# A change to a kernel

A Trainium2 kernel in Tile. Each change is traced through the code before it is run; then its result is given, and at the end why.

## The inputs

From the reference program:

~~~python
D_MODEL = 2048
BATCH = 1
SEQ = 256
DEPTH = 2
N_A_LAYERS = DEPTH // 2
N_B_LAYERS = DEPTH - N_A_LAYERS
EPS = 1e-6
GLA_HEADS = 4
GLA_KEY_DIM = D_MODEL // 2
GLA_VAL_DIM = D_MODEL
GLA_HEAD_K = GLA_KEY_DIM // GLA_HEADS
GLA_HEAD_V = GLA_VAL_DIM // GLA_HEADS
GLA_GATE_RANK = 16
GLA_GATE_NORMALIZER = 16.0
GLA_CHUNK = 64
MOBA_HEADS = 16
MOBA_HEAD_DIM = D_MODEL // MOBA_HEADS
MOBA_BLOCK = 256
MOBA_TOPK = 3
MOBA_Q_CHUNK = 32
REL_BUCKETS = 32
REL_MAX_DISTANCE = 128
FFN_HIDDEN = ((8 * D_MODEL // 3 + 255) // 256) * 256
CONV_WIDTH = 3
kernel_name = "yoco_gla_moba_convffn_t5bias"
_drawn_inputs = setup_inputs
def setup_inputs(seed: int = 0) -> dict:
    key = jax.random.key(seed)
    ks = jax.random.split(key, 21)
    f32 = jnp.float32
    def nrm(k, shape, scale):
        return jax.random.normal(k, shape, f32) * scale
    def gain(k, shape):
        return 1.0 + 0.02 * jax.random.normal(k, shape, f32)
    D, KD, VD, R = D_MODEL, GLA_KEY_DIM, GLA_VAL_DIM, GLA_GATE_RANK
    HD = MOBA_HEADS * MOBA_HEAD_DIM
    F = FFN_HIDDEN
    return {
        "x": nrm(ks[0], (BATCH, SEQ, D), 1.0),
        "gla_norm": gain(ks[1], (N_A_LAYERS, D)),
        "gla_w_in": nrm(ks[2], (N_A_LAYERS, D, 2 * KD + 2 * VD), D ** -0.5),
        "gla_gk_w1": nrm(ks[3], (N_A_LAYERS, D, R), D ** -0.5),
        "gla_gk_w2": nrm(ks[4], (N_A_LAYERS, R, KD), R ** -0.5),
        "gla_gk_b": nrm(ks[5], (N_A_LAYERS, KD), 0.1),
        "gla_o_norm": gain(ks[6], (N_A_LAYERS, GLA_HEAD_V)),
        "gla_w_out": nrm(ks[7], (N_A_LAYERS, VD, D), VD ** -0.5),
        "kv_norm": gain(ks[8], (D,)),
        "kv_w": nrm(ks[9], (D, 2 * HD), D ** -0.5),
        "k_norm_w": gain(ks[10], (MOBA_HEAD_DIM,)),
        "moba_norm": gain(ks[11], (N_B_LAYERS, D)),
        "moba_w_q": nrm(ks[12], (N_B_LAYERS, D, HD), D ** -0.5),
        "moba_q_norm": gain(ks[13], (N_B_LAYERS, MOBA_HEAD_DIM)),
        "moba_w_out": nrm(ks[14], (N_B_LAYERS, HD, D), HD ** -0.5),
        "rel_bias": nrm(ks[15], (REL_BUCKETS, MOBA_HEADS), 0.2),
        "ffn_norm": gain(ks[16], (DEPTH, D)),
        "ffn_w_up": nrm(ks[17], (DEPTH, D, 2 * F), D ** -0.5),
        "ffn_conv_w": nrm(ks[18], (DEPTH, CONV_WIDTH, 2 * F), CONV_WIDTH ** -0.5),
        "ffn_conv_b": nrm(ks[19], (DEPTH, 2 * F), 0.02),
        "ffn_w_down": nrm(ks[20], (DEPTH, F, D), F ** -0.5),
    }
def setup_inputs(seed=0):
    import zlib
    import numpy as np
    out = dict(_drawn_inputs(seed))
    spreads = {}
    factors = {'gla_o_norm': 4.389,
     'kv_norm': 8.0,
     'k_norm_w': 8.0,
     'moba_norm': 8.0,
     'moba_q_norm': 8.0,
     'ffn_norm': 3.051,
     'ffn_conv_b': 3.02,
     'rel_bias': 3.101}
    for name, (base, spread) in spreads.items():
        noise = np.random.default_rng([zlib.crc32(name.encode()), seed]).standard_normal(out[name].shape)
        drawn = base * np.exp(spread * noise) if base else spread * noise
        out[name] = __import__('jax').numpy.asarray(drawn.astype(out[name].dtype))
    for name, factor in factors.items():
        out[name] = (out[name] * factor).astype(out[name].dtype)
    return out
~~~

## The kernel

This version passes the check below. Parts that the changes do not touch are left out, as marked.

~~~python
import math
from contextlib import ExitStack, nullcontext
import concourse.bass as bass
import concourse.tile as tile
from concourse import mybir
from concourse._compat import with_exitstack
F32 = mybir.dt.float32
F32R = mybir.dt.float32r
I32 = mybir.dt.int32
AF = mybir.ActivationFunctionType
OP = mybir.AluOpType
AX = mybir.AxisListType
PSUM = bass.MemoryType.PSUM
DRAM = bass.MemoryType.DRAM
D = 2048
S = 256
KT = D // 128
NP = KT // 2
KD = 1024
VD = 2048
GH = 4
HV = VD // GH
MH = 16
F = 5632
FT = F // 128
EPS = 1e-6
NEG = -3.0e38
C_GN, C_KVN, C_MN, C_FN, C_ON, C_KN, C_QN, C_CW = 0, 16, 32, 48, 80, 84, 85, 86
C_CB = C_CW + 2 * 3 * 2 * FT
NC_COLS = C_CB + 2 * 2 * FT
def _order(text):
    words = text.replace("|", " ").split()
    return [(int(k.rstrip("+")), k.endswith("+")) for k in words], len(text.split("|")[1].split())
EARLY = (1, 3, 5, 7, 9, 11, 13)
ORDERS = {
    "go": [_order("0 1+ 2 3+ 4 | 5 6 7"), _order("0 2 1+ 3+ 4 | 5 6 7")],
    "dn0": [_order("0 2 4 6 8 1+ 10 3+ 12 5+ 14 7+ 16 9+ 17 11+ 13+ 18 15+ | 19 20 21"),
            _order("0 2 4 1+ 6 3+ 8 5+ 10 7+ 12 9+ 14 11+ 13+ 16 15+ 18 17+ 19 | 20 21")],
    "mo": [_order("0 2 1+ 3+ 4 | 5 6 7"), _order("0 2 1+ 3+ 4 | 5 6 7")],
    "dn1": [_order("0 2 4 6 8 1+ 10 3+ 12 5+ 14 7+ 16 9+ 17 11+ 13+ 18 15+ | 19 20 21"),
            _order("0 1+ 2 3+ 4 5+ 6 7+ 8 9+ 10 11+ 12 13+ 14 15+ 16 17+ 18+ | 19 20 21")],
    "k": [_order("0 1+ 2 3+ 4+ | 5 6 7")],
    "mq": [_order("0 1 2+ 3 4 | 5 6 7")],
    "up": [_order("0 1 2 3+ 4 5+ | 6 7")] + [_order("0 1 2 3+ 4 | 5 6 7")] * 4,
    "g": [_order("0 2 5 1+ 3+ 4+ | 6 7")],
}
DIRECT = ("k", "mq", "g", "up")
BLOCKS = (0, 4, 8, 12, 16)
GROUPS = [j for j in range(FT // 2) if j not in BLOCKS and j - 1 not in BLOCKS]
TURNS = ((0, (1, 2)), (0, (1, 2)), (1, (0, 1)), (1, (0, 1)), (1, (1, 2)), (1, (1, 2)))
class WeightStream:
    AHEAD = 2
    def __init__(self, tc, raw, parts):
        self.tc, self.nc, self.raw, self.parts = tc, tc.nc, raw, parts
        self.chunks, self.halves = [], []
        self.tiles, self.split = {}, {}
        self.n_dma = self.n_split = 0
        self.cuts, self.lead, self.deep, self.free = {}, {}, set(), set()
        self.sums, self.slot, self.first = {}, None, []
        self.latest = []
    def add(self, w, g, cols):
        for c0 in range(0, cols, 2048):
            n = min(2048, cols - c0)
            for o in range(0, n, 1024):
                self.halves.append((len(self.chunks), o, "plain"))
            self.chunks.append((w, g, c0, n))
    def add_quads(self, w, g, order, deep, free):
        first = len(self.halves)
        for i, (_, seven) in enumerate(order[0]):
            c = len(self.chunks)
            self.halves += ([(c, 0, "b11"), (c, 1024, "wide"), (c, 0, "t13"), (c, 0, "t24")] if seven else
                            [(c, 0, "wide"), (c, 1024, "wide")])
            self.chunks.append((w, g, 2048 * i, 2048))
        if deep:
            self.deep.update(range(first, len(self.halves)))
        if free:
            self.free.update(range(first, len(self.halves)))
    def _dma(self, upto):
        while self.n_dma < min(upto, len(self.chunks)):
            w, g, c0, n = self.chunks[self.n_dma]
            t = self.raw.tile([128, 2048], F32, name="wraw")
            for a, b in self.cuts.get(self.n_dma, ((0, n),)):
                rows = w[g, 128 * c0:128 * (c0 + n)].rearrange("(p c) -> p c", p=128)
                self.nc.sync.dma_start(t[:, a:b], rows[:, a:b])
                for job in self.lead.get((self.n_dma, a), ()):
                    job()
            self.tiles[self.n_dma] = t
            self.n_dma += 1
    def _sums(self, c):
        V, src = self.nc.vector, self.tiles[c]
        t13, t24 = (self.slot([128, 1024], F32, k) for k in ("t13", "t24"))
        V.tensor_sub(t13, src[:, 512:1536], src[:, 0:1024])
        V.tensor_add(t24[:, :512], t13[:, 512:], src[:, :512])
        V.tensor_sub(t24[:, 512:], src[:, 1536:], t24[:, :512])
        self.sums[c] = {"t13": t13, "t24": t24}
    def behind(self):
        stack = ExitStack()
        for ins in self.latest:
            stack.enter_context(self.tc.issue_after(ins))
        return stack
    def in_order(self, n, engine):
        return self.tc.issue_after(self.latest[engine]) if n not in self.free and self.latest else nullcontext()
    def prefetch(self, i):
        nc = self.nc
        while self.n_split < len(self.halves):
# ... lines 106 to 109 left out
            self._dma(c + 1)
            for c_, _, kind_ in self.halves[n:n + (5 if n in self.deep else 3)]:
                if kind_ == "b11" and c_ not in self.sums:
                    self._dma(c_ + 1)
                    self._sums(c_)
            src = self.sums[c][kind] if kind in ("t13", "t24") else self.tiles[c][:, o:o + 1024]
            if kind == "b11":
                src = src[:, :512]
            if kind != "plain" and n % 4 == 3 or n in self.deep and n % 2:
                hi, lo = self.slot([128, 1024], F32R, "whi"), self.slot([128, 1024], F32R, "wlo")
            else:
                hi = self.parts.tile([128, 1024], F32R, name="whi")
                lo = self.parts.tile([128, 1024], F32R, name="wlo")
            for a, b in ((0, 512), (512, 1024)) if n < 2 else ((0, src.shape[1]),):
                with self.tc.issue_after(self.first[min(n, 1)]) if n + a else nullcontext():
                    with self.in_order(n, 0):
                        one = nc.scalar.copy(hi[:, a:b], src[:, a:b])
                with self.in_order(n, 1):
                    two = nc.vector.tensor_sub(lo[:, a:b], src[:, a:b], hi[:, a:b].bitcast(F32))
                self.latest = [one.ins, two.ins]
            self.split[n] = (hi, lo)
            self.n_split += 1
            if kind == "t24":
                del self.sums[c]
            if kind == "wide" and o == 1024 or kind == "plain" and (
                    self.n_split == len(self.halves) or self.halves[self.n_split][0] != c):
                del self.tiles[c]
                self._dma(c + 4)
    def get(self, i):
        self.prefetch(i)
        return self.split.pop(i)
@with_exitstack
def trunk(ctx: ExitStack, tc: tile.TileContext, xT, x0g, x_tok, cst, msk, w1p, w2a, w_k, w_qa, w_v2, w_v, w_gs, w_g, w_go,
# ... lines 143 to 145 left out
    V, A, T = nc.vector, nc.scalar, nc.tensor
    keep = ctx.enter_context(tc.tile_pool(name="keep", bufs=1))
    big = ctx.enter_context(tc.tile_pool(name="big", bufs=38))
    raw = ctx.enter_context(tc.tile_pool(name="raw", bufs=3))
    parts = ctx.enter_context(tc.tile_pool(name="parts", bufs=3))
    tmp = ctx.enter_context(tc.tile_pool(name="tmp", bufs=7))
    small = ctx.enter_context(tc.tile_pool(name="small", bufs=2))
    banks = ctx.enter_context(tc.tile_pool(name="banks", bufs=8, space=PSUM))
    dram = ctx.enter_context(tc.tile_pool(name="dram", bufs=1, space=DRAM))
    def slot(shape, dt, name):
        return big.tile(shape, dt, name=name, tag="slot")
    def temp(name, shape=(128, 2, S), dt=F32):
        return tmp.tile(list(shape), dt, name=name, tag="temp")
    def bank(name, shape):
        return banks.tile(list(shape), F32, name=name, tag="bank")
    def accs():
        return [bank(f"acc{t}", (128, 512)) for t in range(2)]
    ws = WeightStream(tc, raw, parts)
    plan = [(w_v2, 1, 16384), (w_v, 2, 8192), (w_k, "k", None), (w_qa, 2, 8192), (w_gs, "g", None), (w_g, 2, 8192), (w_go, "go", None),
            (w_up0s, w_up0, "up"), (w_dn0, "dn0", None),
            (w_mq, (0,), 8192), (w_mqs, "mq", None), (w_mq, (1,), 8192), (w_kk, 4, 8192), (w_kv, 4, 8192), (w_mo, "mo", None),
            (w_up1s, w_up1, "up"), (w_dn1, "dn1", None)]
    for w, groups, cols in plan:
        if cols == "up":
            for J in range(FT // 2):
                if J in BLOCKS:
                    ws.add_quads(w, BLOCKS.index(J), ORDERS["up"][BLOCKS.index(J)], False, False)
                elif J in GROUPS:
                    ws.add(groups, GROUPS.index(J), 8192)
            continue
        if cols is None:
            for g, order in enumerate(ORDERS[groups]):
                ws.add_quads(w, g, order, groups in ("go", "mo"), groups == "mo")
            continue
        for g in range(groups) if isinstance(groups, int) else groups:
            ws.add(w, g, cols)
    ws.slot = slot
    hs = [slot([128, 2, 2, S], F32, f"h{p}") for p in range(NP // 2)]
    h = [hs[p // 2][:, p % 2] for p in range(NP)]
    cs = keep.tile([128, NC_COLS], F32, name="cs")
    mk = keep.tile([128, 256], F32, name="mk")
    ones = keep.tile([128, 128], F32R, name="ones")
    kqw = keep.tile([128, 1], F32, name="kqw")
    mhalf = keep.tile([128, 8], F32, name="mhalf")
# ... lines 190 to 199 left out
    def load_x(p, i=slice(0, 2), queue=nc.sync):
        return queue.dma_start(h[p][:, i], xT[p].rearrange("a (b c) -> a b c", b=2)[:, i])
    begun = A.dma_start(h0[:, 0], x0g)
    with tc.issue_after(begun.ins):
        begun = load_x(0, 1, A)
    with tc.issue_after(begun.ins):
        A.preload_act_table_set("natural_log_exp_and_others")
        load_x(1, queue=A)
    ws.cuts = {0: ((0, 512), (512, 1024), (1024, 2048)), 1: ((0, 1024), (1024, 2048))}
    ws.lead[2, 0] = [lambda: nc.sync.dma_start(cs[:, :C_CW], cst[:, :C_CW])]
    for p, at in ((2, (1, 1024)), (3, (2, 0)), (4, (3, 0)), (5, (4, 0)), (6, (5, 0)), (7, (6, 0))):
        ws.lead.setdefault(at, []).append(lambda p=p: load_x(p))
    w1f = slot([128, KT, 16], F32, "w1f")
    w2s = slot([17, KD], F32, "w2s")
    def load_rest():
        nc.sync.dma_start(w1f.rearrange("a b c -> a (b c)"), w1p)
        nc.sync.dma_start(w2s, w2a)
        nc.sync.dma_start(cs[:, C_CW:], cst[:, C_CW:])
        nc.sync.dma_start(mk, msk)
    def load_rows(c):
        xt.append(slot([128, 2, 512], F32, "xt"))
        nc.sync.dma_start(xt[c], x_tok[:, :, 512 * c:512 * c + 512].rearrange("t p f -> p t f"))
    xt = []
    for c in range(4):
        ws.lead.setdefault((5 + c, 0), []).append(lambda c=c: load_rows(c))
    ws.lead[9, 0] = [load_rest]
    ws._dma(3)
    ident = mk[:, 0:128]
    tri = mk[:, 128:256].bitcast(I32)
    def col(c):
        return gn[:, c - C_GN:c - C_GN + 1] if C_GN <= c < C_GN + KT else cs[:, c:c + 1]
    def make_xw(p, c, name, src):
        x = slot([128, 2, 2 * S], F32R, name)
        for i in range(2):
            n = col(c + 2 * p + i)
            if not ws.first:
                hi = V.tensor_scalar(x[:, i, :S], src[:, i, :], n, None, op0=OP.mult)
            else:
                hi = A.activation(x[:, i, :S], src[:, i, :], AF.Copy, scale=n)
            ws.first.append(hi.ins)
            V.scalar_tensor_tensor(x[:, i, S:], src[:, i, :], n, x[:, i, :S].bitcast(F32),
                                   op0=OP.mult, op1=OP.subtract)
        return x
    def spread_sum(ps, sq):
        halves_ = temp("sum_parts", dt=F32R)
        split(halves_[:, 0], halves_[:, 1], sq)
        for i in range(2):
            T.matmul(ps, ones, halves_[:, i], start=i == 0, stop=i == 1)
    cur = [0]
    later = []
    def after(steps, job):
        later.append((cur[0] + steps, job))
    def step():
        due = [job for at, job in later if at <= cur[0]]
        later[:] = [(at, job) for at, job in later if at > cur[0]]
        for job in due:
            job()
        halves_ = ws.get(cur[0])
        cur[0] += 1
        return halves_
    def gemm_tok(xs, groups=1, evacuate=lambda ps: ps):
        out_ = [accs() for _ in range(groups)]
        for q0 in range(0, KT, 2):
            for ps in out_:
                hi, lo = step()
                for ks in ((0,), (1,)) if cur[0] < 3 and groups > 1 else ((0, 1),):
                    tiles_ = [(q0 + k, t, k * 512) for k in ks for t in range(2)]
                    for x0 in (0, S):
                        for kt, t, c in tiles_:
                            T.matmul(ps[t], xs(kt)[:, x0 + 128 * t:x0 + 128 * t + 128], hi[:, c:c + 512],
                                     start=kt == 0 and x0 == 0, stop=False)
                    for kt, t, c in tiles_:
                        T.matmul(ps[t], xs(kt)[:, 128 * t:128 * t + 128], lo[:, c:c + 512],
                                 start=False, stop=kt == KT - 1)
        got = out_ if groups > 1 else evacuate(out_[0])
        ws.prefetch(cur[0])
        return got
    def behind(job):
        with ws.behind():
            job()
    def combine(k, halves_, into, wait=0):
        (a0, a1), (b0, b1) = halves_
        t = temp("comb", (128, 4, 128))
        V.tensor_add(t[:, 0], a1, b1)
        V.tensor_sub(t[:, 1], t[:, 0], a0)
        V.tensor_sub(t[:, 2], a0, a1)
        V.tensor_sub(t[:, 3], b0, t[:, 1])
        def rounded():
            c = slot([128, 4, 2, 128], F32R, "comb")
            split(c[:, :, 0], c[:, :, 1], t)
            into[k] = c
        if wait:
            after(wait, lambda: behind(rounded))
        else:
            rounded()
    def combine_parts(k, xs, into, wait=0):
        t = temp("whole")
        V.tensor_add(t, xs[k][:, :, :S], xs[k][:, :, S:])
        combine(k, [(t[:, i, :128], t[:, i, 128:]) for i in range(2)], into, wait)
    def combine_late(k, xs, into):
        behind(lambda: combine_parts(k, xs, into, 2))
    def sevens(name):
        return {k for order, _ in ORDERS[name] for k, seven in order if seven}
    def down(name, xs, combos, res, done, jobs, only=None):
        for b, (order, n_tail) in enumerate(ORDERS[name]):
            if only not in (None, b):
                continue
            loaded = (name, b) != ("dn1", 1)
            new = [k for k, seven in order if seven and k not in combos]
            todo = {i: list(js) for i, js in jobs.get(b, {}).items()}
            for k in new:
                at = next(i for i, (k_, _) in enumerate(order) if k_ == k)
                back, make = {"dn": (4, combine_late), "up": (2, combine_late)}.get(name[:2], (2, combine_parts))
                todo.setdefault(max(at - back, 0), []).append(lambda k=k, make=make: make(k, xs, combos))
            p = {}
            left = dict.fromkeys(range(1, 9), 0)
# ... lines 316 to 319 left out
            def prods(*todo, apart=()):
                w = step()
                for n, _, _ in todo:
                    if n not in p:
                        p[n] = bank(f"p{n}", (128, 512))
                turns = [(xi, wi, job) for xi, wi in ((0, 0), (1, 0), (0, 1)) for job in todo]
                if apart:
                    turns.sort(key=lambda turn: apart.index(turn[2][0]))
                for xi, wi, (n, x, f) in turns:
                    left[n] -= 1
                    T.matmul(p[n], x[xi], w[wi][:, 512 * f:512 * f + 512], start=n not in begun, stop=left[n] == 0)
                    begun.add(n)
            def part(k, i, t):
                x = xs[k][:, i, 128 * t:]
                return x[:, :128], x[:, S:S + 128]
            def comb(k, f):
                return combos[k][:, f, 0], combos[k][:, f, 1]
# ... lines 337 to 396 left out
    def rows(xs):
        return lambda kt: xs[kt // 2][:, kt % 2, :]
    def split(dst_hi, dst_lo, src):
        A.copy(dst_hi, src)
        V.tensor_sub(dst_lo, src, dst_hi.bitcast(F32))
    class Norm:
        def __init__(self, c, name, woven=False):
            self.c, self.name, self.is_woven, self.xs = c, name, woven, []
            self.ss = small.tile([128, 2, 4], F32, name="ss_n")
        def operand(self, p, src):
            self.xs.append(make_xw(p, self.c, self.name, src))
        def square(self, t, c, src):
            A.activation(temp("junk", (128, 512)), src, AF.Square, accum_out=self.ss[:, t, c:c + 1])
        def close(self):
            m = small.tile([128, 2], F32, name="m_n")
            self.col = small.tile([128, 2], F32, name="col_n")
            V.tensor_reduce(m, self.ss, axis=AX.X, op=OP.add)
            V.tensor_scalar(m, m, 1.0 / D, EPS, op0=OP.mult, op1=OP.add)
            nc.gpsimd.tensor_tensor(self.col, m, mhalf[:, :2], op=OP.pow)
        def weave(self):
            self.woven = small.tile([128, 2], F32, name="woven_n")
            for t in range(2):
                for i in range(4):
                    q = 2 * (i % 2) + t
                    A.copy(self.woven[32 * i:32 * i + 32, t:t + 1], self.col[32 * q:32 * q + 32, i // 2:i // 2 + 1])
        def spread(self, to):
            d = temp("diag", (128, 2, 128))
            for t in range(2):
                V.tensor_scalar(d[:, t], ident, self.col[:, t:t + 1], None, op0=OP.mult)
            ps = bank("row", (128, S))
            spread_sum(ps, d.rearrange("p a b -> p (a b)"))
            A.copy(to, ps[:to.shape[0]])
# ... lines 429 to 442 left out
    vg = [[slot([128, 2, 512], F32R, f"vg{hd}") for t in range(2)] for hd in range(GH)]
    def split_rows(v, src, scale):
        A.activation(v[:, 0, :], src, AF.Copy, scale=scale)
        V.scalar_tensor_tensor(v[:, 1, :], src, scale, v[:, 0, :].bitcast(F32), op0=OP.mult, op1=OP.subtract)
    def v_out(v, ps, n):
        r0, r1 = (n.col[:, t:t + 1] for t in range(2))
        split_rows(v[0], ps[0], r0)
        A.activation(v[1], ps[1], AF.Copy, scale=r1)
    def mix(out_, v, n, ph, pl, p1):
        vh, vl = v[0][:, 0, n:n + 128], v[0][:, 1, n:n + 128]
        T.matmul(out_, vh, ph, start=True, stop=False)
        T.matmul(out_, vh, pl, start=False, stop=False)
        T.matmul(out_, vl, ph, start=False, stop=False)
        T.matmul(out_[:, 128:], v[1][:, n:n + 128], p1, start=False, stop=True)
    def turned(name, groups, a=4, t=2):
        scratch_ = dram.tile([groups, 4, 32, 4, a * t * 32], F32, name=name)
        def fresh():
            return slot([128, 4, a, t, 32], F32, "z")
        def square(z, src, t):
            V.transpose(z[:, :, :, t].rearrange("p q a c -> p a q c"), src.rearrange("p (a q c) -> p a q c", q=4, c=32))
        def store(g, z):
            nc.gpsimd.dma_start(scratch_[g].rearrange("i r q x -> (i r) (q x)"),
                                z.rearrange("p q a t c -> p (q a t c)"))
        def load(g):
            f = slot([128, 4, a * t * 32], F32, "turned")
            for q in range(4):
                nc.gpsimd.dma_start(f[32 * q:32 * q + 32], scratch_[g][:, :, q].rearrange("i r x -> r i x"))
            return f.rearrange("p i (a t c) -> p a t i c", a=a, t=t)
        def through(g, z, jobs, fetch=2):
            got = {}
            after(1, lambda: store(g, z))
            after(fetch, lambda: got.update(f=load(g)))
            def run(job):
                with ws.behind():
                    job(got["f"])
            for lag, job in jobs:
                after(lag, lambda job=job: run(job))
        return fresh, square, through
    w1s = [slot([128, 8, 128], F32R, f"w1s{i}") for i in range(2)]
# ... lines 482 to 492 left out
    def gate_rank():
        zps = bank("z", (128, 512))
        for kt in range(KT):
            T.matmul(zps, w1s[kt // 8][:, kt % 8, :], xs(kt), start=kt == 0, stop=kt == KT - 1)
        zt, zl = temp("zt", (16, S)), temp("zl", (16, S))
        A.copy(zt, zps[:16, S:])
        A.copy(zl, zps[32:48, :S])
# ... lines 500 to 505 left out
    def gate_logits(hd):
        gp = bank("gk", (128, 2, S))
        for i in range(2):
            T.matmul(gp[:, i, :], w2t[:, (2 * hd + i) * 128:(2 * hd + i + 1) * 128], zst,
                     start=True, stop=True)
        gp = gp.rearrange("p a b -> p (a b)")
        A.activation(la[hd // 2][:, hd % 2], gp, AF.Abs)
        A.activation(ng[hd // 2][:, hd % 2], gp, AF.Relu, scale=-1.0 / 16.0)
    def gate_decay():
        for i in range(2):
            A.activation(la[i], la[i], AF.Exp, scale=-1.0)
        for i in range(2):
            A.activation(la[i], la[i], AF.Ln, bias=1.0)
            V.scalar_tensor_tensor(la[i], la[i], -1.0 / 16.0, ng[i], op0=OP.mult, op1=OP.subtract)
        for hd in range(GH):
            V.tensor_tensor_scan(bt[hd // 2][:, hd % 2], smask, la[hd // 2][:, hd % 2], 0.0, OP.mult, OP.add)
    def gate_split():
        for i in range(2):
            split(w1s[i][:, :, :16], w1s[i][:, :, 32:48], w1f[:, 8 * i:8 * i + 8, :])
        A.copy(w2t[0:17], w2s)
        A.copy(w2t[64:81], w2s)
        V.tensor_sub(w2t[32:49], w2s, w2t[0:17].bitcast(F32))
    def v_gla(hd, ps):
        for t in range(2):
            split_rows(vg[hd][t], ps[t], nrm.col[:, t:t + 1])
    after(18, gate_split)
    after(21, gate_rank)
# ... lines 533 to 539 left out
        after(0, lambda hd=hd, ps=ps: v_gla(hd, ps))
    def chunks(t):
        return t.rearrange("p a (c j) -> p a c j", j=64)
    def tiles(t):
        return t.rearrange("p a (c j) -> p a c j", j=128)
    kie, qq, dec = [], [], []
    def blocks(t):
        return t.rearrange("p (t i c) -> p t i c", t=2, i=4)
    def ordered(name, f, scale):
        w = temp(name)
        for i in range(2):
            A.activation(blocks(w[:, i]), f[:, i], AF.Copy, scale=scale[i] if isinstance(scale, list) else scale)
        return w
    def chunks(t):
        return t.rearrange("p a (c j) -> p a c j", j=64)
    def tiles(t):
        return t.rearrange("p a (c j) -> p a c j", j=128)
    kie, qq, dec = [], [], []
    def keys(hd, f):
        k = ordered("k", f, 1.0)
        b = bcum[hd]
        d = small.tile([128, 2, 4], F32, name="dec", bufs=4)
        last = chunks(b)[:, :, :, 63:64]
        A.activation(d[:, :, :, None], last, AF.Exp)
        ke = slot([128, 2, 2, 2, 128], F32, "kie")
        qk = slot([128, 2, 2 * S], F32, "qq")
        eb = temp("eb")
        A.activation(eb, b, AF.Exp, scale=-1.0)
        V.tensor_mul(ke[:, :, :, 0, :], tiles(k), tiles(eb))
        A.copy(ke[:, :, :, 1, 64:], ke[:, :, :, 0, 64:])
        db = temp("db")
        V.tensor_sub(chunks(db), last.to_broadcast([128, 2, 4, 64]), chunks(b))
        A.activation(db, db, AF.Exp)
        V.tensor_mul(ke[:, :, :, 1, :64], tiles(k)[:, :, :, :64], tiles(db)[:, :, :, :64])
        V.tensor_mul(qk[:, :, 384:448], ke[:, :, 0, 1, :64], d[:, :, 1:2].to_broadcast([128, 2, 64]))
        V.tensor_mul(qk[:, :, 448:512], k[:, :, 64:128], db[:, :, 64:128])
        kie.append(ke)
        qq.append(qk)
        dec.append(d)
    def queries(hd, f):
        q = ordered("q", f, 1.0)
        eb = temp("eb")
        A.activation(eb, bcum[hd], AF.Exp)
        qk = qq[hd]
        V.tensor_mul(qk[:, :, :S], q, eb)
        A.copy(qk[:, :, 256:320], qk[:, :, 128:192])
        V.tensor_mul(qk[:, :, 320:384], qk[:, :, 192:256], dec[hd][:, :, 2:3].to_broadcast([128, 2, 64]))
    def evacuated(ps, scale):
        z = fresh()
        for t in range(2):
            tok = temp("tok", (128, 512))
            A.activation(tok, ps[t], AF.Copy, scale=scale[:, t:t + 1])
            square(z, tok, t)
        return z
    fresh, square, through = turned("keys", 2)
    zs = {}
    def key_rows(t, g, x):
        if t == 0:
            zs[g] = fresh()
        A.activation(x, x, AF.Copy, scale=nrm.col[:, t:t + 1])
        square(zs[g], x, t)
        if t:
            through(g, zs[g], [(8 + i, lambda f, hd=2 * g + i, i=i: keys(hd, f[:, 2 * i:2 * i + 2]))
                               for i in range(2)])
    x_sums = {}
    down("k", nrm.xs, x_sums, None, key_rows, {})
    att = slot([128, 2, 512], F32, "att")
    nc.gpsimd.memset(att, 0.0)
    heads = [{} for _ in range(GH)]
    def gla_scores(hd):
# ... lines 610 to 621 left out
        ar = slot([128, 2, 384], F32R, "attr")
        split(ar[:, 0], ar[:, 1], at[:, 0:384])
        heads[hd]["p"] = ar
    def gla_values(hd):
        p, v = heads[hd].pop("p"), vg[hd]
        o = slot([128, 2, 512], F32, "o")
        ss = small.tile([128, 2], F32, name="ss_o", bufs=4)
        for t, parts_ in enumerate((((0, 0),), ((1, 0), (2, 1)))):
# ... lines 630 to 633 left out
            A.copy(o[:, t, :], op)
            A.activation(temp("junk", (128, 512)), op, AF.Square, accum_out=ss[:, t:t + 1])
        r = small.tile([128, 2], F32, name="r_o", bufs=4)
        V.tensor_scalar(r, ss, 1.0 / HV, EPS, op0=OP.mult, op1=OP.add)
        nc.gpsimd.tensor_tensor(r, r, mhalf[:, :2], op=OP.pow)
        heads[hd]["o"], heads[hd]["r"] = o, r
    col16 = small.tile([128, 2], F32, name="col16", bufs=1)
    V.tensor_scalar(col16, nrm.col, 1.0 / 16.0, None, op0=OP.mult)
    fresh, square, through = turned("queries", 2)
    for g in range(2):
        z = gemm_tok(xs, 1, lambda ps: evacuated(ps, col16))
        jobs = []
        for i in range(2):
            hd = 2 * g + i
            jobs += [(8 + i, lambda f, hd=hd, i=i: queries(hd, f[:, 2 * i:2 * i + 2]))]
            after((10, 22)[g] + i, lambda hd=hd: gla_scores(hd))
            after((12, 24)[g] + i, lambda hd=hd: gla_values(hd))
        through(g, z, jobs)
    go, go_sums = [], {}
    def gated(c, f):
        g = ordered("g", f[:, 2 * (c % 2):], [col(C_ON + 2 * (c % 2) + i) for i in range(2)])
        gx = slot([128, 2, 2 * S], F32R, "go")
        split(gx[:, :, :S], gx[:, :, S:], g)
        if c in sevens("go"):
            combine(c, [(g[:, i, :128], g[:, i, 128:]) for i in range(2)], go_sums)
        go.append(gx)
    def gate(hd, ps):
        z = fresh()
        for t in range(2):
            g = temp("tok", (128, 512))
            A.activation(g, ps[t], AF.Silu, scale=nrm.col[:, t:t + 1])
            V.scalar_tensor_tensor(g, heads[hd]["o"][:, t, :], heads[hd]["r"][:, t:t + 1], g,
                                   op0=OP.mult, op1=OP.mult)
            square(z, g, t)
        return z
    fresh, square, through = turned("gates", GH)
    zg = {}
    def gate_rows(t, hd, g):
        if t == 0:
            zg[hd] = fresh()
        A.activation(g, g, AF.Silu, scale=nrm.col[:, t:t + 1])
        V.scalar_tensor_tensor(g, heads[hd]["o"][:, t, :], heads[hd]["r"][:, t:t + 1], g, op0=OP.mult, op1=OP.mult)
        square(zg[hd], g, t)
        if t:
            through(hd, zg[hd], [(8 + hd + 2 * i, lambda f, c=2 * hd + i: gated(c, f)) for i in range(2)])
    down("g", nrm.xs, x_sums, None, gate_rows, {})
    for hd in (2, 3):
        z = gemm_tok(xs, 1, lambda ps: gate(hd, ps))
        through(hd, z, [(8 + hd + i, lambda f, c=2 * hd + i: gated(c, f)) for i in range(2)])
    def lag_of(J):
        if J + 1 in BLOCKS:
            order, n_tail = ORDERS["up"][BLOCKS.index(J + 1)]
            pairs = sum(seven for _, seven in order)
            return 2 * len(order) + 2 * pairs if pairs > 1 else 2 * (len(order) - n_tail) + 2 * pairs + 2
        if J - 1 in BLOCKS:
            return 13
        return 9 if J < FT // 2 - 2 else 8
    def ffn(layer, nrm, then):
        xs = rows(nrm.xs)
        hid, sums = [], {}
        whole = [None, None]
        cw = C_CW + layer * 3 * 2 * FT
        cb = C_CB + layer * 2 * FT
        turned = dram.tile([FT // 2, 16, 32, 4, 64], F32, name=f"turned{layer}")
        def square(ps):
            z = slot([128, 16, 2, 32], F32, "z")
            for t in range(2):
                tok = temp("tok", (128, 512))
                A.activation(tok, ps[t], AF.Copy, scale=nrm.woven[:, t:t + 1])
                V.transpose(z[:, :, t, :], tok.rearrange("p (a b) -> p a b", b=32))
            return z
        def store(J, z):
            nc.gpsimd.dma_start(turned[J].rearrange("(a i) r q c -> (i r) a (q c)", a=4),
                              z.rearrange("p (a q) t c -> p a (q t c)", a=4))
        def load(J):
            f = slot([128, 4, S], F32, "upT")
            for q in range(4):
                nc.gpsimd.dma_start(f[32 * q:32 * q + 32].rearrange("p a (i c) -> p (a i) c", i=4),
                                  turned[J][:, :, q, :].rearrange("a r c -> r a c"))
            return f
        def convolve(j, t):
            au = temp("au")
            with ws.behind():
                for i in range(2):
                    n = i * FT + j
                    A.activation(au[:, i, :], t[:, i, :], AF.Identity, bias=col(cb + n),
                                 scale=col(cw + 2 * 2 * FT + n))
            for i in range(2):
                n = i * FT + j
                V.scalar_tensor_tensor(au[:, i, 1:], t[:, i, :S - 1], col(cw + 2 * FT + n), au[:, i, 1:],
                                       op0=OP.mult, op1=OP.add)
                V.scalar_tensor_tensor(au[:, i, 2:], t[:, i, :S - 2], col(cw + n), au[:, i, 2:],
                                       op0=OP.mult, op1=OP.add)
            A.activation(au[:, 0, :], au[:, 0, :], AF.Silu)
            V.tensor_mul(au[:, 0, :], au[:, 0, :], au[:, 1, :])
            if j % 2 == 0:
                hid.append(slot([128, 2, 2 * S], F32R, "hid"))
            split(hid[-1][:, j % 2, :S], hid[-1][:, j % 2, S:], au[:, 0, :])
            whole[j % 2] = (au[:, 0, :128], au[:, 0, 128:])
            if j % 2 and j // 2 in EARLY:
                combine(j // 2, whole, sums)
        f, first = {}, {}
        def onto(J, z):
            lag = lag_of(J)
            after(1, lambda: store(J, z))
            after(lag - 7, lambda: f.update({J: load(J)}))
            for i in range(2):
                after(lag + 2 * i, lambda i=i: convolve(2 * J + i, f[J][:, 2 * i:2 * i + 2, :]))
        def up_rows(t, J, x):
            if t == 0:
                first[J] = slot([128, 16, 2, 32], F32, "z")
            A.activation(x, x, AF.Copy, scale=nrm.woven[:, t:t + 1])
            V.transpose(first[J][:, :, t, :], x.rearrange("p (a b) -> p a b", b=32))
            if t:
                onto(J, first[J])
        x_sums = {}
        for J in range(FT // 2):
            if J in BLOCKS:
                b = BLOCKS.index(J)
                down("up", nrm.xs, x_sums, None, lambda t, c, x: up_rows(t, J + c - 2 * b, x), {}, b)
            elif J in GROUPS:
                onto(J, gemm_tok(xs, 1, square))
        then(hid, sums)
    def scratch(name):
        t = dram.tile([2, 128, D], F32, name=name)
        return lambda a, c: t[a, :, 512 * c:512 * c + 512]
    def onward(nrm, keep_row, parked=None):
        sums = {}
        def done(t, c, x):
            sums[t, c] = x
            nc.gpsimd.dma_start(keep_row(t, c), x)
            nrm.square(t, c, x)
        def back(q):
            tp = bank("hf", (128, 2, S))
            for i in range(2):
                for t in range(2):
                    f = 128 * (q % 2 * 2 + i)
                    to = tp[:, i, 128 * t:128 * t + 128]
                    if nrm.is_woven:
                        to = tp[:, i, :].rearrange("p (t i c) -> p i t c", t=2, i=4)[:, 2 * t:2 * t + 2]
                    T.transpose(to, sums[t, q // 2][:, f:f + 128], ident)
            nrm.operand(q, tp)
            if parked is not None:
                x = temp("hf")
                A.copy(x, tp)
                nc.gpsimd.dma_start(parked[q], x.rearrange("a b c -> a (b c)"))
        return done, back
    def middle(name, xs, combos, res, nrm, keep_row, at, feature_major, parked=None):
        done, back = onward(nrm, keep_row, parked)
        jobs = {}
        for q, (b, i) in enumerate(at):
            jobs.setdefault(b, {}).setdefault(i, []).append(lambda q=q: back(q))
        down(name, xs, combos, res, done, jobs)
        for q in range(len(at), NP):
            after(1 if feature_major else q - 3, lambda q=q: back(q))
        after(2 if feature_major else 3, nrm.close)
        if feature_major:
            after(3, nrm.weave)
    rows1, rows2, rows3 = scratch("rows1"), scratch("rows2"), scratch("rows3")
    hspill = dram.tile([NP, 128, 2 * S], F32, name="hspill")
    def from_input(t, c):
        return x_tok[t, :, 512 * c:512 * c + 512]
    def last_down(hid, sums):
        def done(t, c, x):
            (A if t and c % 2 else nc.sync).dma_start(out[t, :, 512 * c:512 * c + 512], x)
        down("dn1", hid, sums, rows3, done, {})
    n_ffn = Norm(C_FN, "xw", True)
    middle("go", go, go_sums, from_input, n_ffn, rows1, TURNS, True)
    n_q = Norm(C_MN, "xw")
    ffn(0, n_ffn, lambda hid, sums: middle("dn0", hid, sums, rows1, n_q, rows2,
                                            ((1, 1), (1, 2), (1, 2), (1, 2)), False, hspill))
    V.scalar_tensor_tensor(kqw, col(C_KN), 128.0 ** -0.5, col(C_QN), op0=OP.mult, op1=OP.mult)
    bias, bias_from = [], []
    bscr = dram.tile([MH, 384], F32, name="bscr")
    def bias_inputs():
        oh = slot([32, 384], F32, "oh")
        rl = small.tile([32, MH], F32, name="rl", bufs=1)
        nc.gpsimd.dma_start(oh, onehot)
        nc.gpsimd.dma_start(rl, rel)
        bias_from.extend((oh, rl))
    def bias_rows():
        oh, rl = bias_from
        bp = bank("biasrow", (MH, 384))
        T.matmul(bp, rl, oh, start=True, stop=True)
        brow = temp("brow", (MH, 384))
        A.copy(brow, bp)
        V.memset(brow[:, 0:127], NEG)
        nc.gpsimd.dma_start(bscr, brow)
    def bias_load(g):
        t = slot([128, 4, S], F32, "bias")
        s = bscr[:]
        nc.gpsimd.dma_start(t, bass.AP(tensor=s.tensor, offset=s.offset + 4 * g * 384,
                                       ap=[[1, 128], [384, 4], [1, S]]))
        bias.append(t)
    head_z, head_square, head_through = turned("heads", 8)
    def head_rows(t_, sq, t, src):
        r = n_q.col[:, t:t + 1]
        A.activation(sq[:, t, :], src, AF.Square, scale=r)
        A.activation(t_[:, t, :], src, AF.Copy, scale=r)
    def head_norm(ps, name):
        t_, sq = slot([128, 2, 512], F32, name), slot([128, 2, 512], F32, "hsq")
        for t in range(2):
            head_rows(t_, sq, t, ps[t])
        return head_scaled(t_, sq)
    def head_scaled(t_, sq):
        ss = small.tile([128, 8], F32, name="ss")
        V.tensor_reduce(ss, sq.rearrange("p t (h d) -> p (t h) d", d=128), axis=AX.X, op=OP.add)
        V.tensor_scalar(ss, ss, 1.0 / 128, EPS, op0=OP.mult, op1=OP.add)
        rr = small.tile([128, 8], F32, name="rr")
        nc.gpsimd.tensor_tensor(rr, ss, mhalf, op=OP.pow)
        u = t_.rearrange("p t (h d) -> p (t h) d", d=128)
        V.tensor_mul(u, u, rr[:, :, None].to_broadcast([128, 8, 128]))
        z = head_z()
        for t in range(2):
            head_square(z, t_[:, t], t)
        return z
    def features(x, f, scale, t0):
        A.activation(f[0].rearrange("p a (i c) -> p a i c", i=4), x[:, :, 0], AF.Copy, scale=scale)
        for c in range(2):
            w = temp("feat", (128, 2, S - 128 * t0))
            for i in range(2):
                A.activation(w[:, i].rearrange("p (t i c) -> p t i c", i=4, c=32), x[:, 2 * c + i, t0:], AF.Copy,
                             scale=scale)
            split(f[1][c][:, :, 0, :], f[1][c][:, :, 1, :], w)
    qf, kf, ox, ox_sums = [], [], [], {}
    pts, p0s, p1s = [], [], []
    prob_z, prob_square, prob_through = turned("probs", MH // 2, 3)
    def softmax(hd):
# ... lines 862 to 865 left out
        for i, (a, b) in enumerate(((0, 0), (0, 1), (1, 0))):
            T.matmul(sp[:, 128:384], q1[:, a, :], k1[:, b, :], start=i == 0, stop=i == 2)
        s = temp("s", (128, 384))
        st = small.tile([128, 4], F32, name="st")
        bt = bias[hd // 4][:, hd % 4, :]
        for t, (c0, c1) in enumerate(((0, 128), (128, 384))):
            n = c1 - c0
            rev = bass.AP(tensor=bt.tensor, offset=bt.offset + n - 1, ap=[bt.ap[0], [-1, n]])
            V.tensor_tensor_reduce(s[:, c0:c1], sp[:, c0:c1], rev, -1.0, 3.0e38, OP.add, OP.min,
                                   st[:, t:t + 1])
            A.activation(s[:, c0:c1], s[:, c0:c1], AF.Exp, bias=st[:, t:t + 1], scale=-1.0,
                         accum_out=st[:, 2 + t:3 + t])
        V.reciprocal(st[:, 2:4], st[:, 2:4])
        for t, (c0, c1) in enumerate(((0, 128), (128, 384))):
            V.tensor_scalar(s[:, c0:c1], s[:, c0:c1], st[:, 2 + t:3 + t], None, op0=OP.mult)
        if hd % 2 == 0:
            pts.append(prob_z())
        prob_square(pts[-1], s, hd % 2)
        if hd % 2:
# ... lines 885 to 887 left out
    def spread_weights(hd, f):
        if hd % 8 == 0:
            p1s.append(slot([128, 8, 128], F32, "p1"))
        if hd % 2 == 0:
            p0s.append(slot([128, 2, 2, S], F32R, "p0"))
        hi, lo = (p0s[-1][:, hd % 2, i].rearrange("p (a i c) -> p a i c", a=2, i=4) for i in range(2))
        split(hi, lo, f[:, :2])
        A.copy(p1s[-1][:, hd % 8].rearrange("p (i c) -> p i c", i=4), f[:, 2])
    def values(v, p):
# ... lines 897 to 901 left out
        o = slot([128, 2, 2 * S], F32R, "ox")
        split(o[:, :, :S], o[:, :, S:], op)
        if p in sevens("mo"):
            w = slot([128, 2, S], F32, "ow")
            A.copy(w, op)
            def sums():
                with ws.behind():
                    combine(p, [(w[:, i, :128], w[:, i, 128:]) for i in range(2)], ox_sums)
            after(2, sums)
        ox.append(o)
    xkv = []
    values_at = [cur[0] + 66 + 8 + 3]
# ... lines 914 to 918 left out
    def fetch(m):
        hf.append(slot([128, 2, 2, S], F32, "hf"))
        for q in (0, 1):
            nc.gpsimd.dma_start(hf[m][:, q], hspill[2 * m + q].rearrange("a (b c) -> a b c", b=2))
    for m in range(NP // 2):
        after(18 + m, lambda m=m: fetch(m))
    for p in range(NP):
        after(26 + p, lambda p=p: xkv.append(make_xw(p, C_KVN, "xkv", hf[p // 2][:, p % 2])))
    xs = rows(n_q.xs)
    q8, rows_of = [], {}
    def q_features(g, z):
        if g % 2 == 0:
            q8.append(slot([128, 8, 128], F32, "q0"))
        q1 = slot([128, 4, 2, 128], F32R, "q1")
        f = (q8[-1][:, g % 2 * 4:g % 2 * 4 + 4], (q1[:, 0:2], q1[:, 2:4]))
        qf.append(f)
        head_through(g, z, [(11, lambda x: features(x, f, 1.0, 1))])
    def q_rows(t, c, x):
        if t == 0:
            rows_of[c] = slot([128, 2, 512], F32, "q"), slot([128, 2, 512], F32, "hsq")
        head_rows(*rows_of[c], t, x)
        if t:
            q_features(1 + c, head_scaled(*rows_of[c]))
    q_features(0, gemm_tok(xs, 1, lambda ps: head_norm(ps, "q")))
    down("mq", n_q.xs, {}, None, q_rows, {})
    q_features(3, gemm_tok(xs, 1, lambda ps: head_norm(ps, "q")))
    xs = rows(xkv)
    for g in range(4):
# ... lines 947 to 949 left out
        f = (k8[:, g % 2 * 4:g % 2 * 4 + 4], [slot([128, 2, 2, S], F32R, f"k1{c}") for c in range(2)])
        kf.append(f)
        head_through(4 + g, z, [(10, lambda x, f=f: features(x, f, kqw, 0))])
        for i in range(4):
# ... lines 954 to 964 left out
def _chunks(w):
    import numpy as np
    g, _, n = w.shape
    full = n // 2048 * 2048
    body = w[:, :, :full].reshape(g, 128, full // 2048, 2048).transpose(0, 2, 1, 3).reshape(g, -1)
    return np.ascontiguousarray(np.concatenate([body, w[:, :, full:].reshape(g, -1)], axis=1))
def _groups(w, width):
    k, n = w.shape
    return _chunks(w.reshape(k // 128, 128, n // width, width).transpose(2, 1, 0, 3)
                   .reshape(n // width, 128, -1))
def _both_groups(w):
    k, _ = w.shape
    return _chunks(w.reshape(k // 256, 2, 128, 2, 512).transpose(2, 0, 3, 1, 4).reshape(1, 128, -1))
def _quads(w, orders):
    import numpy as np
    k, n = w.shape
    q = w.reshape(k // 256, 2, 128, n // 1024, 2, 512).transpose(3, 2, 0, 1, 4, 5)
    q = np.stack([q[..., 0, 0, :], q[..., 0, 1, :], q[..., 1, 1, :], q[..., 1, 0, :]], axis=3)
    rows_ = []
    for g, (order, n_tail) in enumerate(orders):
        body, tail = (q[g][:, [k for k, _ in part]] for part in (order[:-n_tail], order[-n_tail:]))
        tail = tail[:, :, [0, 3, 1, 2]].reshape(128, n_tail, 2, 2, 512).transpose(0, 2, 1, 3, 4)
        rows_.append(np.concatenate([body.reshape(128, -1), tail.reshape(128, -1)], axis=1))
    return _chunks(np.stack(rows_))
def _pairs(w):
    k, n = w.shape
    return w.reshape(k, 2, n // 256, 128).transpose(0, 2, 1, 3).reshape(k, n)
def _columns(w, starts, width):
    import numpy as np
    w = _pairs(w)
    return np.concatenate([w[:, 512 * j:512 * j + width] for j in starts], axis=1)
def _buckets():
    import numpy as np
    d = np.arange(256)
    big = 16 + (np.log(np.maximum(d, 1).astype(np.float32) / np.float32(16))
                / np.float32(math.log(8.0)) * np.float32(16)).astype(np.int32)
    b = np.where(d < 16, d, np.minimum(big, 31))
    oh = np.zeros((32, 384), np.float32)
    oh[b, 127 + d] = 1.0
    return oh
def kernel(**inputs):
# ... lines 1006 to 1009 left out
    def cols(v):
        return np.ascontiguousarray(v.reshape(-1, 128).T)
    def slab(t):
        return np.ascontiguousarray(t.reshape(NP, 2, 128, S).transpose(0, 2, 1, 3)).reshape(NP, 128, 2 * S)
# ... lines 1014 to 1052 left out
    args = [nc.dram_tensor(n, v.shape, mybir.dt.from_np(v.dtype), kind="ExternalInput").ap()
            for n, v in arrays.items()]
    args.append(nc.dram_tensor("out_0_dram", (2, 128, D), F32, kind="ExternalOutput").ap())
# ... lines 1056 to 1061 left out
~~~

## The check

Each version is built for the chip and then run in the instruction-level simulator with its race detector on. The run must end, and the outputs must be finite and agree with the reference within bounds. A version can fail by a data race, a semaphore race, a deadlock, NaN or inf, wrong values, a read of memory that it has not written, or a refusal by the build. The simulator fills memory that was never written with NaN and refuses most reads of bytes that still belong to an earlier tile. Tile gives a tile its slot at its first write; tiles of one tag take their slots in the order in which the code first writes them, while other ready work may be reordered; a deadlock over slots is found when the kernel is built.

## Change 1, to the kernel above

~~~diff
--- before.py
+++ after.py
@@ -41,7 +41,7 @@
             _order("0 1+ 2 3+ 4 5+ 6 7+ 8 9+ 10 11+ 12 13+ 14 15+ 16 17+ 18+ | 19 20 21")],
     "k": [_order("0 1+ 2 3+ 4+ | 5 6 7")],
     "mq": [_order("0 1 2+ 3 4 | 5 6 7")],
-    "up": [_order("0 1 2 3+ 4 5+ | 6 7")] + [_order("0 1 2 3+ 4 | 5 6 7")] * 4,
+    "up": [_order("0 1 2 3+ 4 5+ | 6 7")] * 5,
     "g": [_order("0 2 5 1+ 3+ 4+ | 6 7")],
 }
 DIRECT = ("k", "mq", "g", "up")
@@ -687,11 +687,10 @@
             return 2 * len(order) + 2 * pairs if pairs > 1 else 2 * (len(order) - n_tail) + 2 * pairs + 2
         if J - 1 in BLOCKS:
             return 13
-        return 9 if J < FT // 2 - 2 else 8
+        return 9 if J < FT // 2 - 2 else 7
     def ffn(layer, nrm, then):
         xs = rows(nrm.xs)
         hid, sums = [], {}
-        whole = [None, None]
         cw = C_CW + layer * 3 * 2 * FT
         cb = C_CB + layer * 2 * FT
         turned = dram.tile([FT // 2, 16, 32, 4, 64], F32, name=f"turned{layer}")
@@ -711,34 +710,38 @@
                 nc.gpsimd.dma_start(f[32 * q:32 * q + 32].rearrange("p a (i c) -> p (a i) c", i=4),
                                   turned[J][:, :, q, :].rearrange("a r c -> r a c"))
             return f
-        def convolve(j, t):
-            au = temp("au")
-            with ws.behind():
-                for i in range(2):
-                    n = i * FT + j
-                    A.activation(au[:, i, :], t[:, i, :], AF.Identity, bias=col(cb + n),
-                                 scale=col(cw + 2 * 2 * FT + n))
+        def taps(j, t, au):
             for i in range(2):
                 n = i * FT + j
-                V.scalar_tensor_tensor(au[:, i, 1:], t[:, i, :S - 1], col(cw + 2 * FT + n), au[:, i, 1:],
+                A.activation(au[i][:, j % 2, :], t[:, i, :], AF.Identity, bias=col(cb + n),
+                             scale=col(cw + 2 * 2 * FT + n))
+            for i in range(2):
+                n = i * FT + j
+                u = au[i][:, j % 2]
+                V.scalar_tensor_tensor(u[:, 1:], t[:, i, :S - 1], col(cw + 2 * FT + n), u[:, 1:],
                                        op0=OP.mult, op1=OP.add)
-                V.scalar_tensor_tensor(au[:, i, 2:], t[:, i, :S - 2], col(cw + n), au[:, i, 2:],
+                V.scalar_tensor_tensor(u[:, 2:], t[:, i, :S - 2], col(cw + n), u[:, 2:],
                                        op0=OP.mult, op1=OP.add)
-            A.activation(au[:, 0, :], au[:, 0, :], AF.Silu)
-            V.tensor_mul(au[:, 0, :], au[:, 0, :], au[:, 1, :])
-            if j % 2 == 0:
-                hid.append(slot([128, 2, 2 * S], F32R, "hid"))
-            split(hid[-1][:, j % 2, :S], hid[-1][:, j % 2, S:], au[:, 0, :])
-            whole[j % 2] = (au[:, 0, :128], au[:, 0, 128:])
-            if j % 2 and j // 2 in EARLY:
-                combine(j // 2, whole, sums)
+        def product(au):
+            A.activation(au[0], au[0], AF.Silu)
+            V.tensor_mul(au[0], au[0], au[1])
+        def hidden(J, au):
+            hid.append(slot([128, 2, 2 * S], F32R, "hid"))
+            split(hid[-1][:, :, :S], hid[-1][:, :, S:], au[0])
+            if J in EARLY:
+                combine(J, [(au[0][:, i, :128], au[0][:, i, 128:]) for i in range(2)], sums, 1)
+        def convolve(J, t):
+            au = temp("gate"), temp("value")
+            behind(lambda: taps(2 * J, t[:, 0:2, :], au))
+            after(2, lambda: behind(lambda: taps(2 * J + 1, t[:, 2:4, :], au)))
+            after(3, lambda: behind(lambda: product(au)))
+            after(4, lambda: behind(lambda: hidden(J, au)))
         f, first = {}, {}
         def onto(J, z):
             lag = lag_of(J)
             after(1, lambda: store(J, z))
-            after(lag - 7, lambda: f.update({J: load(J)}))
-            for i in range(2):
-                after(lag + 2 * i, lambda i=i: convolve(2 * J + i, f[J][:, 2 * i:2 * i + 2, :]))
+            after(max(lag - 7, 2), lambda: f.update({J: load(J)}))
+            after(lag, lambda: convolve(J, f[J]))
         def up_rows(t, J, x):
             if t == 0:
                 first[J] = slot([128, 16, 2, 32], F32, "z")
~~~

### Trace

1. The diff, hunk by hunk.
 - `ORDERS["up"]`: all five entries become `0 1 2 3+ 4 5+ | 6 7`. It touches the weight stream's halves, `x_sums`, and the `t13`, `t24`, `whi`, `wlo` tiles of tag `slot`.
 - `lag_of`: the last return is 7 instead of 8 for J = 20, 21. `whole` is removed.
 - `convolve` now handles a whole J in four jobs (`taps` twice, `product`, `hidden`), with two `temp` tiles [128, 2, 256] held across steps, and all jobs inside `behind`.
 - `onto`: load at `max(lag - 7, 2)`, one `convolve` per J.

2. Names and shapes.
 - `behind` is a function of `trunk`, visible in `ffn`; `after`, `split` and `combine` likewise. No reader of `whole` remains in `ffn`.
 - `temp("gate")` and `temp("value")` have the default shape (128, 2, S).
 - `taps(2 * J, t[:, 0:2, :], au)` and `t[:, 2:4, :]` are the old slices `2*i:2*i+2`.
 - `au[i][:, j % 2, :]` is [128, 256], written whole by the Identity activation before the multiply-adds touch `u[:, 1:]` and `u[:, 2:]`. Both j parities are written before `product` reads `au[0]` whole.
 - `split(hid[-1][:, :, :S], ...)` gets [128, 2, 256] on every side. Engines and memories are as before, all SBUF.

3. Halves of a block. A plain item gives two and a seven item four, so `0 1 2 3+ 4 5+ 6 7` gives 6*2 + 2*4 = 20; the old blocks 1 to 4 gave 18. Does a changed count break the choice `n % 4 == 3`? Over one layer the shift is 4*2 = 8, so `dn0` starts at the same residue. Inside a block one half in four still takes tag `slot`. The host array comes from `_quads`, which stacks 8 items of 2048 per group whatever the order. The call is in the part of `kernel` left out, so whether it uses `ORDERS["up"]` is not visible. Block 0 already had this order.

4. Combos. `new = [k for k, seven in order if seven and k not in combos]` gives 3 and 5 in block 0. In blocks 1 to 4 it is empty, since `x_sums` is one dict for the whole layer. `combos[5]` is therefore written before its later reads, and costs one slot up to block 16.

5. Lags. Let a group end at step c.
 - J = 3, 7, 11, 15: `pairs` is now 2, so the lag is 2*8 + 2*2 = 20, just after the 20-step block. Load at c+13, `taps` at c+20 and c+22, `product` c+23, `hidden` c+24.
 - J = 0, 4, 8, 12, 16: 9. J = 1, 5, ..., 17: 13. J = 2, 6, ..., 18 and 19: 9. J = 20, 21: 7.
 The load follows the store: `after(1, ...)`, then at least 2. Tile tracks the DRAM tile `turned`, so the DMA order has its semaphore. `f[J]` is filled at least 7 steps before `convolve(J, f[J])`, or 5 for J = 20 and 21.

6. `hid` is filled by append, so do the `hidden` jobs run in order of J? Take J = 3 ending at c.
 - J = 2 ended at c-8: `hidden` at c+5. J = 3: c+24.
 - J = 4 ends in the tail, which starts at c+16, so its `hidden` is at c+29 or later. J = 5 ends by about c+20: about c+37.
 - J = 6 ends at c+28: c+37+4 = c+41.
 At the end, with E the return of the last group: J = 19 at E-16+9+4 = E-3, J = 20 at E-8+11 = E+3, J = 21 at E+11. The order is monotone.

7. Is `hid[21]` present when `dn0` reads it? Its first order is `0 2 4 6 8 1+ ...| 19 20 21`; the first five items alone take 10 steps, and 20 and 21 stand in the tail. `dn1` has the same first order. `sums` holds 1 to 13 long before E: J = 13's extra step from `wait=1` is far earlier. So `k not in combos` sees the same set as before; 15 and 17 are made from `hid` by `combine_late`.

8. Temp slots, 7. At `taps`: gate and value. `tok` of the evacuation adds one or two. The closest overlap is J = 5 with J = 6 at c+37: J = 6's job was queued at c+28, J = 5's `hidden` at about c+36, so gate 5, gate 6 and value 6 are live, then `comb` of 5: four. With a `tok` pair that is six. In a block, J = 2 runs at c+1 to c+5, before the tail, and J = 3 starts once the block is over. What temps `down` holds in its tail is left out, but no gate or value is printed as live there.

9. Tag `slot`, 38 tiles. Block 16 is the worst block. `hid` 0 to 14 makes 15, EARLY sums 7, `nrm.xs` 8, `x_sums` 2: 32. Then `upT` of 15 from c+13 (1), `t13` and `t24` of item 5 (2), one `whi`/`wlo` pair (2): at most 37. Do the two pairs of sums overlap? Item 3's `t24` is half 9; item 5's `b11` is half 12, and the look-ahead `halves[n:n + 3]` first reaches it at n = 10, after half 9 is split. They do not. In the tail `t13` and `t24` are gone, and z16 and z17 take their place: at most 37 again.

10. At E-1: `hid` 20, sums 7, `xs` 8, `upT` of 20: 36, plus at most one slot pair of `dn0`: 38. Is that new? In the old code J = 19's first append was at E-7 and `upT` of 20 was loaded at E-7, so the same 36 stood there, and the residue of `dn0` is unchanged by step 3. J = 20's new `hidden` at E+3 comes once `xs` has had its last read. No added tile there.

11. `behind` around the new jobs. It adds NoSync edges from `ws.latest`, instructions already written, to later ones on the same engine. Every edge points forward in program order, so no cycle arises from the edges alone. `after` inside a job is safe: `step` rewrites `later` before it runs `due`.

12. Arithmetic. `taps` uses the same columns `cw + 2*2*FT + n`, `cw + 2*FT + n`, `cw + n` with `n = i * FT + j`. `product` is Silu of the gate times the value, and `combine` gets the halves of `au[0][:, i]` for i = 0, 1, as `whole` held them. `rounded` one step later reads its own tile `t`, so reuse of gate is harmless.

13. Weighing. No certain fault was found. The riskiest new access is the longer hold of `combos[5]` in tag `slot` in block 16, closed by the 37 of step 9, with unseen lines of `down` as the remaining risk of a deadlock. The forecast is a pass.

Verdict before the run: it passes the check (chance of passing: 77 in 100).

### Result

The version passed the check.

## Why change 1 passed

A near version produced NaN or inf:

~~~text
NonfiniteError: turned0_3286 has 32768 nan elements, 100%
~~~

From that version to this one:

~~~diff
--- before.py
+++ after.py
@@ -741,5 +741,5 @@
             lag = lag_of(J)
             after(1, lambda: store(J, z))
-            after(lag - 7, lambda: f.update({J: load(J)}))
+            after(max(lag - 7, 2), lambda: f.update({J: load(J)}))
             after(lag, lambda: convolve(J, f[J]))
         def up_rows(t, J, x):
~~~

The easiest place to break was the order of store and load for J = 20 and 21. `lag_of` now gives them 7, so `lag - 7` is 0. The store is queued by `after(1, lambda: store(J, z))`, and `step` runs a job once `at <= cur[0]`. A load at 0 is therefore written one step before the store that fills `turned[J]`. Tile takes dependences from the order in which the code writes accesses, so the store would merely wait for the load, and the load would read DRAM that nothing has written.

`max(lag - 7, 2)` makes that delay 2, after the store. All other lags are 9, 13 or 20, giving 2, 6 and 13, so the clamp acts on the last two groups alone. The old lag of 8 gave 1, the store's own step, where the store was appended first.

The near version differs in this line only. Its message names `turned0_3286`, the layer 0 scratch, with 32768 NaN elements, 100%. One `load` DMA takes `turned[J][:, :, q, :]`, which is 16*32*64 = 32768 elements: one whole read of unwritten scratch. J = 20 is the likely group, being the first traced with lag 7; the message does not name J.

On a chip. No chip run of this version is shown, and a pass in the simulator leaves that open.

The trace in hindsight. The forecast was right. Step 5 decided it: it lists lag 7 for J = 20, 21 and then says "The load follows the store: `after(1, ...)`, then at least 2". It does not write out 7 - 7 = 0, and step 13 ranks `combos[5]` in tag `slot` as the riskiest access, while the near run points at the load. One time in step 8 is off: `convolve` of J = 5 queues its `hidden` at about c+33, to run at about c+37 as step 6 has it, not at c+36; the order of the two jobs and the count of four temps stand. The recounts hold: 20 halves against 18, lag 20, `hidden` at E-3, E+3 and E+11, at most 37 slots in block 16. Step 3 rested on the `_quads` call left out of `kernel`, and steps 8 and 9 on unseen lines of `down`; the pass settles those doubts about the host layout and a slot deadlock.

To carry over. When a lag constant in a deferred-job scheme is shortened, recompute every delay derived from it for the smallest lag, and check that a scratch load is still traced after the store that fills it.
